# A change to a kernel

A Trainium2 kernel in raw Bass. Each change is traced through the code before it is run; then its result is given, and at the end why.

## The inputs

From the reference program:

~~~python
D_MODEL = 2048
BATCH = 1
SEQ = 256
DEPTH = 1
D_MIX = D_MODEL
C_CONV = D_MIX // 2
HEAD_DIM = 64
N_HEADS = (D_MIX - C_CONV) // HEAD_DIM
N_KV = 2
GROUP = N_HEADS // N_KV
ATTN_W = N_HEADS * HEAD_DIM
KV_W = N_KV * HEAD_DIM
CONV_WIDTH = 31
WINDOW = 128
BLOCK = 128
LN_EPS = 1e-5
NEG_INF = -1e30
DEEPNORM_ALPHA = (2 * DEPTH) ** 0.25
DEEPNORM_BETA = (8 * DEPTH) ** -0.25
SPLIT_SIZES = (C_CONV, C_CONV, C_CONV, ATTN_W, KV_W, KV_W, ATTN_W)
D_IN = sum(SPLIT_SIZES)
SPLIT_POINTS = tuple(int(p) for p in np.cumsum(SPLIT_SIZES)[:-1])
MEM_LEN = 256
EPS = 1e-6
NEG = -1e30
BIG = 1e30
NSA_HEADS = 8
NSA_KV_HEADS = 2
NSA_GROUP = NSA_HEADS // NSA_KV_HEADS
NSA_DK = 128
NSA_DV = 128
CMP_LEN = 32
CMP_STRIDE = 16
CMP_HIDDEN = 256
SEL_BLOCK = 64
SEL_TOP = 16
WINDOW_2 = 512
NSA_QBLOCK = 64
GLA_HEADS = 4
GLA_DK = 128
GLA_DV = 256
GLA_GATE_RANK = 16
GLA_GATE_NORM = 16.0
GLA_CHUNK = 64
D_MIX_2 = NSA_HEADS * NSA_DV + GLA_HEADS * GLA_DV
MEM_HEADS = 4
MEM_DH = 128
def setup_inputs(seed=0):
    out = dict(first_inputs(seed))
    for name, value in second_inputs(seed + 1).items():
        if name != "x":
            out[name + "_2"] = value
    return out
def setup_inputs(seed=0):
    import zlib
    import numpy as np
    out = dict(_drawn_inputs(seed))
    spreads = {}
    factors = {'b_in': 7.48,
     'conv_b': 6.968,
     'conv_ln_g': 2.712,
     'conv_ln_b': 8.0,
     'sinks': 8.0,
     'g_q_2': 2.92,
     'g_kc_2': 7.798,
     'g_ks_2': 5.559,
     'g_kw_2': 5.297,
     'b_gk_2': 3.714,
     'g_gla_out_2': 3.132,
     'g_cross_2': 8.0,
     'g_mem_2': 8.0,
     'g_cq_2': 8.0,
     'g_ck_2': 8.0,
     'g_ffn_2': 8.0}
    for name, (base, spread) in spreads.items():
        noise = np.random.default_rng([zlib.crc32(name.encode()), seed]).standard_normal(out[name].shape)
        drawn = base * np.exp(spread * noise) if base else spread * noise
        out[name] = jnp.asarray(drawn.astype(out[name].dtype))
    for name, factor in factors.items():
        out[name] = (out[name] * factor).astype(out[name].dtype)
    return out
~~~

## The kernel

This version passes the check below. Parts that the changes do not touch are left out, as marked.

~~~python
from contextlib import ExitStack
import concourse.bass as bass
from concourse import mybir
P = 128
ALU = mybir.AluOpType
ACT = mybir.ActivationFunctionType
F32 = mybir.dt.float32
F32R = mybir.dt.float32r
I32 = mybir.dt.int32
U8 = mybir.dt.uint8
AX_X = mybir.AxisListType.X
T = 256
TT = T // P
D = 2048
KT = D // P
NG = 512
# ... lines 17 to 25 left out
KVH = 2
# ... lines 27 to 29 left out
EPS = 1e-6
QH = 8
DK = 128
NCMP = (T - 32) // 16 + 1
CMP_LEN = 32
GH = 4
DV = 256
# ... lines 37 to 42 left out
def stack_kernel(nc, a, out):
    w_in, w_out, w_in2, w_out2 = a["w_in"][0], a["w_out"][0], a["w_in_2"][0], a["w_out_2"][0]
    groups = []
    def group(name, w, col, n, kt=KT, k0=0):
        groups.append(dict(name=name, w=w, col=col, n=n, kt=kt, k0=k0))
    for name, col, n in (("cv0", 0, 512), ("cg0", C, 512), ("cv1", 512, 512), ("cg1", C + 512, 512),
                         ("q0", 3 * C, 512), ("q1", 3 * C + 512, 512), ("kv", 4 * C, 256),
                         ("ga0", 2 * C, 512), ("ga1", 2 * C + 512, 512),
                         ("ag0", 4 * C + 256, 512), ("ag1", 4 * C + 768, 512)):
# ... lines 52 to 54 left out
    for name, col, n in (("ncmp", 1024, 512), ("nq0", 0, 512), ("nq1", 512, 512), ("nslc", 1536, 512),
                         ("nwin", 2048, 512), ("glq0", 2560, 280), ("lq1", 2840, 256),
                         ("lar0", 4632, 272), ("lk", 3096, 512), ("lv0", 3608, 512), ("lv1", 4120, 512),
                         ("lr1", 4904, 512), ("lr2", 5416, 256)):
# ... lines 59 to 67 left out
    for part, (g0, n) in enumerate(PARTS):
# ... lines 69 to 77 left out
    G = {g["name"]: g for g in groups}
# ... lines 79 to 99 left out
    with ExitStack() as ctx:
        def sem(name):
            return ctx.enter_context(nc.semaphore(name))
# ... lines 103 to 107 left out
        def put(name, kib, shape, dt=F32):
            return place(name, at0 + kib, shape, dt)
# ... lines 110 to 113 left out
        aH = put("aH", 80, [P, KT, T], F32R)
        aL = put("aL", 96, [P, KT, T], F32R)
# ... lines 116 to 125 left out
        ones = const("ones", [P, T])
        NCOL = 101
        cols = const("cols", [P, 165])
# ... lines 129 to 131 left out
        bias = const("bias", [P, 2, NG])
# ... lines 133 to 144 left out
        ps_m = [ctx.enter_context(nc.psum_tensor(f"ps_m{i}", [P, NG], F32)) for i in range(4)]
        s_raw = [sem(f"raw_landed{i}") for i in range(NRAW)]
        s_hi = sem("hi_ready")
        s_lo = sem("lo_ready")
        s_used = sem("steps_multiplied")
        s_direct = sem("direct_chunks_multiplied")
        s_free = [sem(f"pair{p}_evacuated") for p in range(2)]
# ... lines 152 to 156 left out
        s_xt = sem("transposed")
# ... lines 158 to 176 left out
        def pair_of(g):
            return g["i"] % 2
        def evacuated(e, g, later=None):
            e.wait_ge(s_free[pair_of(g)], TT * (g["i"] // 2 + 1) + plus(later, TT))
        def psum_ready(e, g, later=None):
            e.wait_ge(s_used, g["s0"] + g["ns"] + plus_steps(later))
# ... lines 183 to 193 left out
        def build_pe(pe, name, src, before=None, only=None, later=None):
            u0, n = builds[name]
            turn = UNITS_GU if name.startswith("gu") else 4
            for u in (range(n) if only is None else only):
                if u0 + u >= turn:
                    pe.wait_ge(s_xl, u0 + u - turn + 1 + plus(later, UNITS_GU))
                    if before is not None:
                        before(u)
                elif before is not None:
                    before(u)
                for k in range(2):
                    for t in range(TT):
                        last = pe.transpose(build_bank(name, u)[:, (2 * k + t) * P:(2 * k + t + 1) * P],
                                            src(2 * u + k, t), ident[:])
                last.then_inc(s_xt, 1)
        def build_act(act, name, dst, gain=None, before=None, only=None, later=None, offset=None):
            u0, n = builds[name]
            for u in (range(n) if only is None else only):
                act.wait_ge(s_xt, u0 + u + 1 + plus(later, UNITS_GU))
                if before is not None:
                    before(u)
                bank = build_bank(name, u)
                if gain is None:
                    act.copy(dst(2 * u, 2).rearrange("p k t -> p (k t)"), bank[:]).then_inc(s_xh, 1)
                else:
                    for k in range(2):
                        dst_k, src_k = dst(2 * u + k, 1).rearrange("p k t -> p (k t)"), bank[:, k * T:(k + 1) * T]
                        if offset is None:
                            last = act.activation(dst_k, src_k, ACT.Copy, scale=gain(2 * u + k))
                        else:
                            last = act.activation(dst_k, src_k, ACT.Identity, scale=gain(2 * u + k),
                                                  bias=offset(2 * u + k))
                    last.then_inc(s_xh, 1)
        def build_dve(dve, name, dst_hi, dst_lo, gain=None, only=None, later=None):
            u0, n = builds[name]
            for u in (range(n) if only is None else only):
                dve.wait_ge(s_xh, u0 + u + 1 + plus(later, UNITS_GU))
                bank = build_bank(name, u)
                if gain is None:
                    dve.tensor_tensor(dst_lo(2 * u, 2).rearrange("p k t -> p (k t)"), bank[:],
                                      dst_hi(2 * u, 2).rearrange("p k t -> p (k t)").bitcast(F32),
                                      ALU.subtract).then_inc(s_xl, 1)
                else:
                    for k in range(2):
                        last = dve.scalar_tensor_tensor(
                            out=dst_lo(2 * u + k, 1).rearrange("p k t -> p (k t)"), in0=bank[:, k * T:(k + 1) * T],
                            scalar=gain(2 * u + k), in1=dst_hi(2 * u + k, 1).rearrange("p k t -> p (k t)").bitcast(F32),
                            op0=ALU.mult, op1=ALU.subtract)
                    last.then_inc(s_xl, 1)
        def built(name, k_tiles_done):
            return builds[name][0] + k_tiles_done // 2
        def A(buf, k0=0):
# ... lines 246 to 251 stand in the diff
                pe.wait_ge(s_free[pair_of(g)], TT * (g["i"] // 2) + plus(later, TT))
            if before is not None:
                before(j)
            pe.wait_ge(s_hi, s + 1 + plus_steps(later))
            pe.wait_ge(s_lo, s + 1 + plus_steps(later))
            n = g["n"]
            for k in range(STEP):
                wh = step_view(hi, s)[:, k * n:(k + 1) * n]
                wl = step_view(lo, s)[:, k * n:(k + 1) * n]
                kk = STEP * j + k
                first, final = kk == 0, kk == g["kt"] - 1
                for t in range(TT):
                    dst = ps_g[pair_of(g)][t][:, :n]
                    xh = opH(kk, 1)[:, 0, t * P:(t + 1) * P]
                    xl = opL(kk, 1)[:, 0, t * P:(t + 1) * P]
                    pe.matmul(dst, xh, wh, start=first, stop=False)
                    pe.matmul(dst, xh, wl, start=False, stop=False)
                    last = pe.matmul(dst, xl, wh, start=False, stop=final)
            last.then_inc(s_used, 1)
# ... lines 271 to 277 left out
        def split_lo(dve, s, later=None):
# ... lines 279 to 283 left out
            dve.tensor_tensor(step_view(lo, s), raw_view(s), step_view(hi, s).bitcast(F32),
                              ALU.subtract).then_inc(s_lo, 1)
# ... lines 286 to 311 left out
        ycH = put("ycH", 136, [P, 8, T], F32R)
        ycL = put("ycL", 181.75, [P, 8, T], F32R)
# ... lines 314 to 316 left out
        CB, CLG, CLB, GM, GC, GME, GF, BGK, GQ, GKC, GKS, GKW, GCQ, GCK = (
            0, 8, 16, 24, 40, 56, 72, 88, 92, 93, 94, 95, 96, 97)
        GNS, GGL = 98, 99
# ... lines 320 to 353 left out
        yn = put("yn", 112, [P, TT, QH, DK])
        yg = put("yg", 120, [P, TT, GH, DV])
# ... lines 356 to 375 left out
        gb = put("gb", 164, [P, GH, T])
        nq = put("nq", 181.75, [P, TT, QH, DK])
        rl = put("rl", 181.75, [P, TT, 1024])
        vl = put("vl", 189.75, [P, TT, GH, DV])
        sS2 = put("sS2", 197.75, [P, 2, 3 * P])
        pT2 = put("pT2", 200.75, [P, 2, 3 * P])
        sT = put("sT", 197.75, [P, 3, GH, P])
        stg2 = put("stg2", 203.75, [P, TT, NG])
        E = [put(f"E{i}", 128 + 4 * i, [P, GH * T]) for i in range(2)]
        QK = [put(f"QK{i}", 148 + 4 * i, [P, GH * T]) for i in range(2)]
        off_bias = small_at["bias"]
        w_gk2 = put("w_gk2", off_bias, [16, 512])
        w_c2 = put("w_c2", off_bias + 2, [P, 2, 2, DK])
        gates = const("gates", [P, TT, 24])
        st2 = const("st2", [P, 160])
        HIDTV_CLEARED = 1
        gz = put("gz", 144, [P, GH * T])
# ... lines 393 to 398 stand in the diff
        mxc = st2[:, 112:128]
        rc = st2[:, 128:144]
        denc = st2[:, 144:160]
        var_ln = stat[:, 0:2]
# ... lines 403 to 406 left out
        ss_g = stat[:, 29:37]
        colq = stat[:, 37:38]
        mean_ln = stat[:, 38:40]
        ss_parts = stat[:, 29:33].rearrange("p (a t) -> p a t", a=2)
# ... lines 411 to 417 stand in the diff
        scr4 = put("scr4", 116, [P, TT, MH, DK])
        ocn = put("ocn", 116, [P, TT, MH, DK])
        ckT = put("ckT", 120, [P, MH, T])
        cqT = put("cqT", 124, [P, MH, T])
# ... lines 422 to 437 left out
        s_pt3 = sem("cross_probs_transposed")
        s_pTc3 = sem("cross_probs_T_ready")
        s_pv3 = sem("cross_pv")
# ... lines 441 to 446 stand in the diff
        s_p2 = sem("layer_two_small_weights_landed")
        s_t2 = sem("bank0_written")
        s_t2c = sem("bank0_copied")
# ... lines 450 to 466 left out
        s_yn2 = sem("pv2_normalized")
        s_z = sem("gate_z_parts")
# ... lines 469 to 474 left out
        s_goc = sem("gla_out_copied")
        s_y2n = sem("nsa_rows_ready")
        s_y2g = sem("gla_rows_ready")
# ... lines 478 to 484 left out
        def _(sp):
# ... lines 486 to 495 left out
            for c, ch in enumerate(chunks[:G["fg0"]["c0"]]):
                g = ch["group"]
                if g is not None and g["name"] == "w2o2" and c == g["c0"]:
                    sp.wait_ge(s_xl, built("y2", KT))
# ... lines 500 to 609 left out
        def _(pe):
            pe.wait_ge(s_pool, 2)
            def x_T(us):
                build_pe(pe, "x", lambda k, t: x[:, t, k * P:(k + 1) * P],
                         lambda u: pe.wait_ge(s_x[u // 2], 16), only=us)
            x_T([0, 1])
            def param_columns():
                pe.wait_ge(s_par, N_PAR)
                pe.wait_ge(s_xl, built("x", KT))
# ... lines 619 to 708 left out
            for g in groups[:11]:
                for j in range(g["ns"]):
                    gemm(pe, g, j, A(aH), A(aL),
                         (lambda j: pe.wait_ge(s_xl, built("x", 2 * j + 2))) if g["i"] == 0 else None)
# ... lines 713 to 742 left out
            def before_wo(g):
                def wait(j):
                    if g["name"] == "wo0":
                        if j == 0:
                            pe.wait_ge(s_ycl, 1)
                        if j >= 4:
# ... lines 749 to 760 stand in the diff
                build_pe(pe, "h", lambda k, t: x[:, t, k * P:(k + 1) * P],
                         lambda u: pe.wait_ge(s_xn, u + 1 if u < 2 else u // 2 + 2), only=us)
            h_T([0, 1])
            t2 = [0]
            def unit_begin(ready=None):
                if t2[0] >= 1:
                    pe.wait_ge(s_t2c, t2[0])
                if isinstance(ready, str):
                    evacuated(pe, G[ready])
                elif ready is not None:
                    pe.wait_ge(s_t2s, ready)
            def unit_end(last):
                last.then_inc(s_t2, 1)
                t2[0] += 1
# ... lines 775 to 783 left out
            def direct(n):
                i, c = divmod(n, 4)
                if n == 0:
                    pe.wait_ge(s_xl, built("h", KT))
# ... lines 788 to 804 left out
            def compressed_k():
                pe.wait_ge(s_p2, 48)
                pe.wait_ge(s_t2c, t2[0])
# ... lines 808 to 811 left out
            def compressed_v():
                pe.wait_ge(s_t2c, t2[0])
# ... lines 814 to 827 left out
            def cmp_pv(i):
                t, kv = i // KVH, i % KVH
                if i == 0:
                    pe.wait_ge(s_c2v, 2)
                    pe.wait_ge(s_t2c, t2[0])
# ... lines 833 to 836 left out
            def scores2(u):
                br, h = divmod(u, QH)
                kT_ = (ksT, kwT)[br]
                if u == 0:
                    pe.wait_ge(s_t2c, t2[0])
# ... lines 842 to 854 left out
            def pv2(u):
# ... lines 856 to 860 left out
                else:
                    pe.wait_ge(s_yn2, u)
# ... lines 863 to 879 left out
            def level_products(i):
                if i == 0:
                    pe.wait_ge(s_t2c, t2[0])
                    pe.wait_ge(s_yn2, 2 * QH)
                    pe.wait_ge(s_pTc2, 2 * QH)
                else:
                    pe.wait_ge(s_gQ, i)
                for h in range(TT if i < 8 else 1):
                    if i >= 1:
                        pe.wait_ge(s_gS, 2 * i + h)
                    for g_ in range(GH):
# ... lines 891 to 893 left out
                        elif i < 8:
                            l_ = r_ = QK[i % 2][:, o:o + P]
                        else:
                            l_, r_ = QK[i % 2][:, g_ * T:g_ * T + P], QK[i % 2][:, g_ * T + P:(g_ + 1) * T]
                        last = pe.matmul(ps_m[2 + h][:, g_ * P:(g_ + 1) * P], l_, r_, start=True, stop=True)
                    last.then_inc(s_gP, 1)
            def gla_out(i):
                t, hp = divmod(i, 2)
# ... lines 902 to 907 stand in the diff
                        last = pe.matmul(dst, sT[:, 0, h, :], vl[:, 0, h, :], start=True, stop=True)
                    else:
                        pe.matmul(dst, sT[:, 2, h, :], vl[:, 0, h, :], start=True, stop=False)
                        last = pe.matmul(dst, sT[:, 1, h, :], vl[:, 1, h, :], start=False, stop=True)
# ... lines 912 to 917 stand in the diff
                    gemm(pe, g, j, A(aH), A(aL),
                         (lambda j: pe.wait_ge(s_xl, built("h", 2 * j + 2))) if g["name"] == "ncmp" else None)
                    here = (g["name"], j)
                    if g["name"] == "ncmp" and j < 6:
# ... lines 922 to 925 left out
                    if here in compress_after:
                        direct(compress_after.index(here))
# ... lines 928 to 939 left out
                    if here == ("nwin", 0):
                        pe.wait_ge(s_t2c, t2[0])
# ... lines 942 to 958 left out
                    if here == ("lk", 1):
                        rows_T([stg2[:, t, 0:16] for t in range(TT)], "lar0")
# ... lines 961 to 967 left out
                        nsa_slot(g["s0"] + j - lq1)
                    i = g["s0"] + j - lq1
                    if i >= 31 and i < 49 and i % 2:
# ... lines 971 to 988 stand in the diff
                    u = g["s0"] + j - G["w2o2"]["s0"] - 4
                    if 0 <= u < 8:
                        build_pe(pe, "mem", lambda k, t: memn[:, t, k * P:(k + 1) * P],
                                 lambda u: pe.wait_ge(s_mem, 16), only=[u])
            def scores3(u):
                if u == 0:
                    pe.wait_ge(s_t2c, t2[0])
# ... lines 996 to 1027 left out
            for g in groups[32:35]:
                for j in range(g["ns"]):
                    op = (aH, aL) if g["name"] == "mq" else (mH, mL)
                    before = None
                    if g["name"] == "mk":
                        before = lambda j: pe.wait_ge(s_xl, built("mem", 2 * j + 2))
                    if g["name"] == "mq":
                        before = lambda j: pe.wait_ge(s_xl, built("hq", 2 * j + 2))
# ... lines 1036 to 1043 left out
                    if here == ("mq", 4):
                        pe.wait_ge(s_xl, built("hq", KT))
# ... lines 1046 to 1064 left out
            for g in groups[35:39]:
                for j in range(g["ns"]):
                    gemm(pe, g, j, A(ocH), A(ocL),
                         (lambda j: pe.wait_ge(s_xl, built("oc", 2 * j + 2))) if g["name"] == "co0" else None)
# ... lines 1069 to 1076 left out
            def gate_up(i, hidden=None, later=None):
                for g in (G[f"fg{i}"], G[f"fu{i}"]):
                    for j in range(g["ns"]):
                        gemm(pe, g, j, A(aH), A(aL),
                             (lambda j: pe.wait_ge(s_xl, built("hf", 2 * j + 2))) if g["name"] == "fg0" else None,
# ... lines 1082 to 1086 left out
            for part, (g0, n) in enumerate(PARTS):
# ... lines 1088 to 1091 left out
                with pe.Fori(0, 2) as it:
                    for i in range(2):
                        g = G[f"fd{part}{i}"]
                        for j in range(g["ns"]):
                            gemm(pe, g, j, A(guH), A(guL),
                                 (lambda j: pe.wait_ge(s_xl, built(f"gu{g0}", 2 * j + 2))) if i == 0 else None,
                                 (it, 2 * g["ns"]))
        @block.scalar
        def _(act):
# ... lines 1101 to 1119 left out
            def exps(u):
                act.wait_ge(s_sm, u + 1)
                act.activation(sS[:, u % 2, 0:P], sS[:, u % 2, 0:P], ACT.Exp, bias=mx[:, u, 0:1],
                               accum_out=den[:, u, 0:1])
                act.activation(sS[:, u % 2, P:], sS[:, u % 2, P:], ACT.Exp, bias=mx[:, u, 1:2],
                               accum_out=den[:, u, 1:2])
                act.activation(esk[:, u, :], mx[:, u, :], ACT.Exp, bias=sinks[:, u:u + 1]).then_inc(s_exp, 1)
# ... lines 1127 to 1139 left out
            for g in groups[:11]:
                for j in range(g["ns"]):
# ... lines 1142 to 1164 left out
                    if i == LNI + 2:
                        act.wait_ge(s_lnc, 2)
                        act.wait_ge(s_conv, conv_units)
                        act.activation(sq_sb[:], cT[:], ACT.Square).then_inc(s_lna, 1)
# ... lines 1169 to 1175 left out
                    if i == LNI + 6:
                        act.wait_ge(s_lnc, LNC_READ_SUMS + 2)
                        for c in range(8):
                            last = act.activation(cT[:, c, :], cT[:, c, :], ACT.Silu,
                                                  scale=cols[:, CLG + c:CLG + c + 1],
                                                  bias=cols[:, CLB + c:CLB + c + 1])
# ... lines 1182 to 1188 left out
                    if i == LNI + 8:
                        act.wait_ge(s_lnc, LNC_READ_SUMS + 3)
                        act.copy(ycH[:], cT[:]).then_inc(s_ych, 1)
# ... lines 1192 to 1206 left out
            def root(ap):
                act.wait_ge(s_var, roots[0] + 1)
                act.activation(ap, ap, ACT.Sqrt).then_inc(s_sqrt, 1)
                roots[0] += 1
            t2 = [0]
            def bank0(*copies):
                act.wait_ge(s_t2, t2[0] + 1)
                for out_, in_, scale in copies:
                    last = act.copy(out_, in_) if scale is None else act.activation(out_, in_, ACT.Copy, scale=scale)
                last.then_inc(s_t2c, 1)
                t2[0] += 1
            def col(c):
                return cols[:, c:c + 1]
# ... lines 1220 to 1222 left out
            def row_squares(part, c0, c1):
                act.wait_ge(s_xn, 4 + part)
                for t in range(TT):
                    if part or t:
                        act.wait_ge(s_act, 2 * part + t)
                    last = act.activation(sq_row[:, c0:c1], x[:, t, c0:c1], ACT.Square,
                                          accum_out=ss_parts[:, part, t:t + 1])
# ... lines 1230 to 1236 left out
            def cmp_exp():
                act.wait_ge(s_csm, 2)
                act.activation(pc[:, :, :, 0:NCMP].rearrange("p t h n -> p (t h) n"),
                               pc[:, :, :, 0:NCMP].rearrange("p t h n -> p (t h) n"), ACT.Exp).then_inc(s_cexp, 1)
            def exps2(u):
                act.wait_ge(s_sm2, u + 1)
                act.activation(sS2[:, u % 2, 0:P], sS2[:, u % 2, 0:P], ACT.Exp, bias=mx2[:, u, 0:1],
                               accum_out=den2[:, u, 0:1])
                act.activation(sS2[:, u % 2, P:], sS2[:, u % 2, P:], ACT.Exp, bias=mx2[:, u, 1:2],
                               accum_out=den2[:, u, 1:2]).then_inc(s_exp2, 1)
# ... lines 1247 to 1252 left out
                if i - 1 in nsa_units:
                    exps2(nsa_units[i - 1])
                if i - 3 in nsa_units:
                    probs2_copy(nsa_units[i - 3])
# ... lines 1257 to 1269 stand in the diff
                    split_hi(act, g["s0"] + j + LEAD)
                    here = (g["name"], j)
                    if g["name"] == "ncmp" and j < 6:
                        h_hi([j + 2])
                    if here == ("ncmp", 5):
                        row_squares(0, 0, 3 * NG)
                    if here == ("ncmp", 6):
                        row_squares(1, 3 * NG, D)
                        root(ss)
# ... lines 1279 to 1281 left out
                    if here == ("nq1", 1):
                        root(ss_q[:, 0])
# ... lines 1284 to 1288 left out
                    if here == ("nslc", 1):
                        root(ss_q[:, 1])
                        act.wait_ge(s_t2, t2[0] + 1)
                        act.activation(hidTk[:, :, 0:2 * NCMP],
                                       ps_m[0][:, 0:64].rearrange("p (a b) -> p a b", a=2)[:, :, 0:2 * NCMP],
                                       ACT.Silu).then_inc(s_t2c, 1)
# ... lines 1295 to 1308 left out
                    if here == ("nwin", 5):
                        act.wait_ge(s_c2v, HIDTV_CLEARED)
                        act.wait_ge(s_t2, t2[0] + 1)
# ... lines 1312 to 1316 left out
                        last.then_inc(s_t2c, 1)
# ... lines 1318 to 1324 left out
                    if here == ("lq1", 1):
                        evacuated(act, G["glq0"])
                        act.activation(gates[:], gates[:], ACT.Sigmoid).then_inc(s_gsig, 1)
                    if here == ("lq1", 3):
                        heads2(qlT, 0, float(DK) ** -0.5)
                    if here == ("lar0", 3):
                        heads2(qlT, 2, float(DK) ** -0.5)
                    if here == ("lk", 2):
                        bank0((aT[:], ps_m[0][0:16, 0:T], None))
                    if here == ("lk", 3):
                        for i in range(2):
                            act.wait_ge(s_t2, t2[0] + 1)
                            for h in (2 * i, 2 * i + 1):
                                last = act.activation(gz[:, h * T:(h + 1) * T], ps_m[0][:, (h % 2) * T:(h % 2 + 1) * T],
                                                      ACT.Identity, bias=col(BGK + h))
                            last.then_inc(s_t2c, 1)
                            t2[0] += 1
                    if here == ("lv0", 2):
                        heads2(klT, 0, None)
                        heads2(klT, 2, None)
# ... lines 1345 to 1365 stand in the diff
                for t in range(TT):
                    act.activation(scratch, src[:, t, :], ACT.Square, accum_out=sums[:, t:t + 1]).then_inc(s_sqs, 1)
                    act.wait_ge(s_sqs, count + t + 1)
            for g in groups[28:32]:
                for j in range(g["ns"]):
                    split_hi(act, g["s0"] + j + LEAD)
                    if g["name"] == "w2o0" and j in gla_units:
                        y2_hi(gla_units[j])
                    u = g["s0"] + j - G["w2o2"]["s0"] - 5
                    if 0 <= u < 8:
                        build_act(act, "mem", A(mH), lambda k: col(GME + k), only=[u])
                    if u == 0:
                        squares(memn, ss_m, sq_m[:], 0)
            build_act(act, "mem", A(mH), lambda k: col(GME + k), only=list(range(g["s0"] + 7 - G["w2o2"]["s0"] - 4, 8)))
            root(ss_m)
            evacuated(act, G["w2o3"])
            evacuated(act, G["w2o2"])
            def exps3(u):
                act.wait_ge(s_sm3, u + 1)
                for t in range(TT):
                    last = act.activation(sS3[:, u, t, :], ps_m[2 * (u % 2)][:, t * T:(t + 1) * T], ACT.Exp,
                                          bias=mx3[:, u, t:t + 1], accum_out=den3[:, u, t:t + 1])
# ... lines 1388 to 1424 left out
            def gate_up(i, hidden=None, at=None, later=None):
# ... lines 1426 to 1435 left out
                for j in range(8):
                    split_hi(act, G[f"fu{i}"]["s0"] + j + LEAD, later)
                    if j == 0:
# ... lines 1439 to 1443 left out
                        for t in range(TT):
                            act.activation(sg[:, t, :], ps_g[pair_of(g)][t][:], ACT.Silu, scale=ss_x3[:, t:t + 1]
                                           ).then_inc(s_free[pair_of(g)], 1)
# ... lines 1447 to 1460 left out
        def _(dve):
            def link(ins):
                n_dve[0] += 1
                ins.then_inc(s_dve, 1)
                dve.wait_ge(s_dve, n_dve[0])
            split_to = [0]
            def keep_up(p):
                for q in range(split_to[0], p + LEAD + 1):
                    split_lo(dve, q)
                    split_to[0] = q + 1
# ... lines 1471 to 1475 left out
            dve.tensor_copy(cols[:], ps_m[2][:, 0:165]).then_inc(s_colsb, 1)
# ... lines 1477 to 1490 left out
            def evac(g, dst):
                psum_ready(dve, g)
                b = bias_slot(dve, g["name"])
                for t in range(TT):
                    dve.tensor_tensor(dst(t), ps_g[pair_of(g)][t][:, :g["n"]], b, ALU.add
                                      ).then_inc(s_free[pair_of(g)], 1)
            def evac_stage(i, name):
# ... lines 1498 to 1504 left out
                for t in range(TT):
                    dve.tensor_tensor(stg[:, t, :], ps_g[pair_of(g)][t][:], b, ALU.add).then_inc(s_free[pair_of(g)], 1)
# ... lines 1507 to 1512 left out
            def conv(n):
                for half, k, c in conv_order[conv_at[0]:conv_at[0] + n]:
# ... lines 1515 to 1522 left out
                    if k == 0:
                        dve.tensor_scalar(cT[:, ct, :], src, w, cols[:, CB + ct:CB + ct + 1], ALU.mult,
                                          ALU.add).then_inc(s_conv, 1)
                    else:
                        dve.wait_ge(s_conv, i - 3)
                        dve.scalar_tensor_tensor(out=cT[:, ct, :], in0=src, scalar=w, in1=cT[:, ct, :],
                                                 op0=ALU.mult, op1=ALU.add).then_inc(s_conv, 1)
# ... lines 1530 to 1556 left out
            def layer_norm_sum(i):
                dve.wait_ge(s_lns, i + 1)
                if i == 0:
                    dve.tensor_scalar(mean_sb[:], ps_m[1][:, 0:T], 1.0 / C, None, ALU.mult).then_inc(s_lnc, 1)
                    dve.wait_ge(s_lnc, 1)
                    dve.tensor_tensor(cT[:], cT[:], mean_sb[:].unsqueeze(1).to_broadcast([P, 8, T]),
                                      ALU.subtract).then_inc(s_lnc, 1)
                else:
                    dve.tensor_scalar(rstd_sb[:], ps_m[1][:, 0:T], 1.0 / C, LN_EPS, ALU.mult,
                                      ALU.add).then_inc(s_lnc, 1)
# ... lines 1567 to 1644 left out
            for j in range(4):
# ... lines 1646 to 1656 left out
                for t in range(TT):
                    dve.tensor_tensor(x[:, t, c], x[:, t, c], ps_g[pair_of(g)][t][:], ALU.add
                                      ).then_inc(s_free[pair_of(g)], 1)
# ... lines 1660 to 1672 left out
            def variance(ap, n, eps=EPS):
                dve.tensor_scalar(ap, ap, 1.0 / n, eps, ALU.mult, ALU.add).then_inc(s_var, 1)
# ... lines 1675 to 1708 left out
            def take(g, t, dst, a0, a1):
                return dve.tensor_scalar(dst, ps_g[pair_of(g)][t][:, a0:a1], r2[:, t:t + 1], None, ALU.mult)
            def evac_rows(name, dst, a0=0, a1=None):
                g = G[name]
                psum_ready(dve, g)
                for t in range(TT):
                    take(g, t, dst(t), a0, a1 or g["n"]).then_inc(s_free[pair_of(g)], 1)
                evacuated(dve, g)
            def head_squares(rows, scratch, sums):
                link(dve.tensor_tensor(scratch, rows, rows, ALU.mult))
                link(dve.tensor_reduce(sums, scratch, AX_X, ALU.add))
            def q_rows(i):
                evac_rows(f"nq{i}", lambda t: nq[:, t, 4 * i:4 * i + 4, :].rearrange("p h d -> p (h d)"))
                rows = nq[:, :, 4 * i:4 * i + 4, :]
# ... lines 1723 to 1731 left out
            def kv_rows(i, name, v_):
                g = G[name]
                psum_ready(dve, g)
                for t in range(TT):
                    take(g, t, stg2[:, t, 0:T], 0, T)
                    take(g, t, v_[:, t, :], T, 2 * T).then_inc(s_free[pair_of(g)], 1)
                evacuated(dve, g)
                rows = stg2[:, :, 0:T].rearrange("p t (h d) -> p t h d", h=KVH)
# ... lines 1740 to 1754 left out
            dve.wait_ge(s_t2c, 2)
# ... lines 1756 to 1791 left out
            dve.tensor_tensor(pcv, pcv, mxc.unsqueeze(2).to_broadcast([P, TT * QH, NCMP]), ALU.subtract).then_inc(s_csm, 1)
# ... lines 1793 to 1798 left out
            dve.tensor_tensor(pcv, pcv, rc.unsqueeze(2).to_broadcast([P, TT * QH, NCMP]), ALU.mult).then_inc(s_t2s, 1)
            keep_up(G["glq0"]["s0"])
            dve.wait_ge(s_t2c, 9)
# ... lines 1802 to 1812 left out
            dve.wait_ge(s_t2c, 12)
            for t in range(TT):
# ... lines 1815 to 1817 left out
                last.then_inc(s_free[pair_of(g)], 1)
            evacuated(dve, g)
            def softmax2(u):
# ... lines 1821 to 1827 left out
                dve.tensor_reduce(mx2[:, u, 1:2], sS2[:, u % 2, P:], AX_X, ALU.max, negate=True).then_inc(s_sm2, 1)
            def normalize2(u):
# ... lines 1830 to 1832 left out
                link(dve.tensor_tensor(rden2[:, u, :], rden2[:, u, :], gates[:, :, 3 * h + 1 + br], ALU.mult))
                if br == 1:
                    dve.wait_ge(s_yn2, u - QH + 1)
                for t in range(TT):
                    last = dve.scalar_tensor_tensor(out=yn[:, t, h, :], in0=ps_m[1][:, t * DK:(t + 1) * DK],
                                                    scalar=rden2[:, u, t:t + 1], in1=yn[:, t, h, :], op0=ALU.mult,
                                                    op1=ALU.add)
                last.then_inc(s_yn2, 1)
            for i in range(4):
# ... lines 1842 to 1847 left out
                dve.wait_ge(s_cpv, i + 1)
                gt = gates[:, t, :].rearrange("p (h b) -> p h b", b=3)[:, 4 * kv:4 * kv + 4, 0:1]
                dve.tensor_tensor(yn[:, t, 4 * kv:4 * kv + 4, :], ps_m[1][:].rearrange("p (h d) -> p h d", h=4),
                                  gt.to_broadcast([P, 4, DK]), ALU.mult).then_inc(s_cyn, 1)
# ... lines 1852 to 1867 stand in the diff
                if i == 16:
                    dve.wait_ge(s_t2c, 14)
                    g = G["lar0"]
                    psum_ready(dve, g)
                    for t in range(TT):
                        take(g, t, stg2[:, t, 0:16], 0, 16)
                        take(g, t, rl[:, t, 0:T], 16, 16 + T).then_inc(s_free[pair_of(g)], 1)
                    evacuated(dve, g)
                if i == 24:
                    dve.wait_ge(s_t2c, 15)
                    evac_rows("lk", lambda t: stg2[:, t, :])
            dve.wait_ge(s_yn2, 2 * QH)
            gbf = gb[:].rearrange("p h t -> p (h t)")
# ... lines 1881 to 1885 left out
            def level_diff(i):
# ... lines 1887 to 1891 left out
                dve.tensor_tensor(e_[:, :, 1, :], b_[:, :, 1, :], ref, ALU.subtract).then_inc(s_gE, 1)
# ... lines 1893 to 1900 left out
            def level_take(i):
                for h in range(TT if i < 8 else 1):
# ... lines 1903 to 1906 left out
                    else:
                        l = LEVELS if i == 0 else LEVELS - i
                        dve.wait_ge(s_gS, 2 * i + h + 1)
                        dve.copy_predicated(sT[:, h], lmask[:, l, :].unsqueeze(1).to_broadcast([P, GH, P]), src
                                            ).then_inc(s_gS, 1)
            keep_up(lq1 + 31)
            dve.wait_ge(s_t2c, 19)
# ... lines 1914 to 1918 left out
            for i in range(1, 9):
# ... lines 1920 to 1922 left out
                    dve.wait_ge(s_gQ, i)
                    level_diff(i + 2)
                keep_up(lq1 + 31 + 2 * i)
# ... lines 1926 to 1951 stand in the diff
                dve.wait_ge(s_go, i + 1)
# ... lines 1953 to 1969 stand in the diff
            for j in gla_units:
                keep_up(G["w2o0"]["s0"] + j)
                y2_lo(gla_units[j])
            def residual(name, later=None):
                g = G[name]
                j = int(name[-1])
                psum_ready(dve, g, later)
                for t in range(TT):
                    c = x[:, t, bass.ds(j * NG + plus(later, 2 * NG), NG)]
                    dve.tensor_tensor(c, c, ps_g[pair_of(g)][t][:], ALU.add).then_inc(s_free[pair_of(g)], 1)
            def mem_units(us):
                build_dve(dve, "mem", A(mH), A(mL), lambda k: cols[:, GME + k:GME + k + 1], only=us)
# ... lines 1982 to 2003 left out
            def cross_rows(name, scale, dst, sums, scratch, rooted_at):
                g = G[name]
                psum_ready(dve, g)
                for t in range(TT):
                    dve.tensor_scalar(dst[:, t].rearrange("p h d -> p (h d)"), ps_g[pair_of(g)][t][:], scale[:, t:t + 1],
                                      None, ALU.mult).then_inc(s_free[pair_of(g)], 1)
# ... lines 2010 to 2014 left out
                dve.tensor_tensor(dst[:], dst[:], sums.rearrange("p (t h) -> p t h", t=TT).unsqueeze(3).to_broadcast(
                    [P, TT, MH, DK]), ALU.mult).then_inc(s_ckr, 1)
# ... lines 2017 to 2027 left out
            for t in range(TT):
                dve.tensor_scalar(cvn[:, t, :], ps_g[pair_of(g)][t][:], ss_m[:, t:t + 1], None,
                                  ALU.mult).then_inc(s_free[pair_of(g)], 1)
# ... lines 2031 to 2051 left out
            def gate_up(i, hidden=None, at=None, later=None):
# ... lines 2053 to 2065 left out
                if hidden is not None:
                    dve.wait_ge(s_xt, built(f"gu{hidden}", 4) + plus(later, UNITS_GU))
                elif i >= 1:
                    dve.wait_ge(s_xt, built(f"gu{i - 1}", 4))
                for t in range(TT):
                    dve.scalar_tensor_tensor(out=hn[:, t, :], in0=ps_g[pair_of(g)][t][:], scalar=ss_x3[:, t:t + 1],
                                             in1=sg[:, t, :], op0=ALU.mult, op1=ALU.mult
                                             ).then_inc(s_free[pair_of(g)], 1)
# ... lines 2074 to 2103 left out
~~~

## The check

Each version is built for the chip and then run in the instruction-level simulator with its race detector on. The run must end, and the outputs must be finite and agree with the reference within bounds. A version can fail by a data race, a semaphore race, a deadlock, NaN or inf, wrong values, a read of memory that it has not written, or a refusal by the build. The simulator fills memory that was never written with NaN and refuses most reads of bytes that still belong to an earlier tile. The race detector takes semaphore waits and drains, with what follows from them, as order. Queue order serves between TensorE's matmuls and transposes, except in the row-tile case below; on another engine it does not order a compute instruction's write after an earlier compute instruction's read, whatever the distance. It also counts as data races, when nothing orders them, two engines on one PSUM bank and 32-partition quadrant, reads included; two matmuls from different row tiles of one tiling mode into one bank and quadrant; and two Pool instructions in which different Q7 cores both read or both write the same 16 partitions, the cores being counted from each operand's start partition. A wait on an engine's compute instruction covers its earlier compute instructions. Most reads of SBUF or PSUM bytes last written under another tensor's name are refused, padding included.

## Change 1, to the kernel above

~~~diff
--- before.py
+++ after.py
@@ -246,6 +246,10 @@
             return lambda k, n: buf[:, k0 + k:k0 + k + n, :]
         def A_at(buf, k0):
             return lambda k, n: buf[:, bass.ds(k0 + k, n), :]
+        def y2_hi_at(k, n):
+            return y2H[:, k:k + n, :] if k < 8 else aH[:, k:k + n, :]
+        def y2_lo_at(k, n):
+            return y2L[:, k:k + n, :] if k < 8 else aL[:, k:k + n, :]
         def gemm(pe, g, j, opH, opL, before=None, later=None):
             s = g["s0"] + j
             if j == 0 and g["i"] >= 2:
@@ -393,6 +397,8 @@
         sq_row = put("sq_row", 181.75, [P, D])
         sq_c = put("sq_c", 127, [2 * NCMP, DK])
         sc8 = put("sc8", 128, [P, TT, GH, DV])
+        y2H = put("y2H", 112, [P, 8, T], F32R)
+        y2L = put("y2L", 197.75, [P, 8, T], F32R)
         mx2, den2 = st2[:, 0:32].rearrange("p (u t) -> p u t", t=2), st2[:, 32:64].rearrange("p (u t) -> p u t", t=2)
         rden2 = st2[:, 64:96].rearrange("p (u t) -> p u t", t=2)
         ss_n = st2[:, 96:112]
@@ -411,7 +417,7 @@
         memn = put("memn", 128, [P, TT, D])
         mH = put("mH", 144, [P, KT, T], F32R)
         mL = put("mL", 181.75, [P, KT, T], F32R)
-        sq_m = put("sq_m", 112, [P, D])
+        sq_m = put("sq_m", 120, [P, D])
         ckn = put("ckn", 197.75, [P, TT, MH, DK])
         cvn = put("cvn", 201.75, [P, TT, MH * DK])
         cqn = put("cqn", 112, [P, TT, MH, DK])
@@ -441,6 +447,8 @@
         s_on = sem("cross_normalized")
         s_sqs = sem("squares_scratch")
         s_ffs = sem("ffn_scale_ready")
+        s_nsq = sem("nsa_row_squares_summed")
+        s_gsq = sem("gla_row_squares_summed")
         sq_f = put("sq_f", 136, [P, D])
         s_var = sem("variances")
         s_sqrt = sem("square_roots")
@@ -749,12 +757,12 @@
                             pe.wait_ge(s_xl, built("yattn", 2 * (j - 4) + 2))
                 return wait
             def y_operand(conv, attn):
-                return lambda k, n: conv[:, k:k + n, :] if k < 8 else attn[:, k:k + n, :]
+                return lambda k, n: conv[:, k:k + n, :] if k < 8 else attn[:, k - 8:k - 8 + n, :]
             for g in groups[11:15]:
                 for j in range(g["ns"]):
                     if (g["name"], j) == ("wo0", 4):
                         build_pe(pe, "yattn", lambda k, t: q_sb[:, t, k * P:(k + 1) * P], before_y)
-                    gemm(pe, g, j, y_operand(ycH, aH), y_operand(ycL, aL), before_wo(g))
+                    gemm(pe, g, j, y_operand(ycH, aH[:, 8:]), y_operand(ycL, aL[:, 8:]), before_wo(g))
                     if g["name"] == "wo0" and j < 3:
                         attn_slot(32 + j)
             def h_T(us):
@@ -902,6 +910,7 @@
                 pe.wait_ge(s_gS, 18)
                 if i >= 2:
                     pe.wait_ge(s_goc, i - 1)
+                    pe.wait_ge(s_gsq, i - 1)
                 for h in (2 * hp, 2 * hp + 1):
                     dst = ps_m[2 + i % 2][:, (h % 2) * DV:(h % 2 + 1) * DV]
                     if t == 0:
@@ -912,6 +921,15 @@
                 last.then_inc(s_go, 1)
             def stg_heads(h, ready):
                 rows_T([stg2[:, t, hh * DK:(hh + 1) * DK] for hh in (h, h + 1) for t in range(TT)], ready)
+            def y2_src(k, t):
+                return yn[:, t, k, :] if k < 8 else yg[:, t, (k - 8) // 2, (k % 2) * P:(k % 2 + 1) * P]
+            def before_y2(u):
+                if u == 0:
+                    pe.wait_ge(s_goc, 4)
+                    pe.wait_ge(s_gsq, 4)
+                    pe.wait_ge(s_y2n, 1)
+                if u == 4:
+                    pe.wait_ge(s_y2g, 1)
             lq1 = G["lq1"]["s0"]
             for g in groups[15:28]:
                 for j in range(g["ns"]):
@@ -971,18 +989,11 @@
                         level_products((i - 31) // 2)
                     if g["name"] == "lr2" and 1 <= j <= 4:
                         gla_out(j - 1)
-            def y2_src(k, t):
-                return yn[:, t, k, :] if k < 8 else yg[:, t, (k - 8) // 2, (k % 2) * P:(k % 2 + 1) * P]
-            def before_y2(u):
-                if u == 0:
-                    pe.wait_ge(s_goc, 4)
-                    pe.wait_ge(s_y2n, 1)
-                if u == 4:
-                    pe.wait_ge(s_y2g, 1)
-            build_pe(pe, "y2", y2_src, before_y2, only=range(0, 4))
+                    if here == ("lr2", 6):
+                        build_pe(pe, "y2", y2_src, before_y2, only=range(0, 4))
             for g in groups[28:32]:
                 for j in range(g["ns"]):
-                    gemm(pe, g, j, A(aH), A(aL),
+                    gemm(pe, g, j, y_operand(y2H, aH[:, 8:]), y_operand(y2L, aL[:, 8:]),
                          (lambda j: pe.wait_ge(s_xl, built("y2", 2 * j + 2))) if g["name"] == "w2o0" else None)
                     if g["name"] == "w2o0" and j in gla_units:
                         build_pe(pe, "y2", y2_src, before_y2, only=gla_units[j])
@@ -1257,13 +1268,36 @@
             def level_exp(i):
                 act.wait_ge(s_gE, i)
                 act.activation(E[i % 2][:], E[i % 2][:], ACT.Exp, scale=1.0 / 16.0).then_inc(s_gX, 1)
-            def log_sigmoid():
-                act.wait_ge(s_t2c, t2[0])
-                act.activation(QK[1][:], gz[:], ACT.Abs).then_inc(s_z, 1)
-                act.wait_ge(s_z, 1)
-                act.activation(QK[1][:], QK[1][:], ACT.Exp, scale=-1.0).then_inc(s_z, 1)
-                act.wait_ge(s_z, 2)
-                act.activation(QK[1][:], QK[1][:], ACT.Ln, bias=1.0).then_inc(s_z, 1)
+            def log_sigmoid(part):
+                if part == 0:
+                    act.wait_ge(s_t2c, t2[0])
+                    act.activation(QK[1][:], gz[:], ACT.Abs).then_inc(s_z, 1)
+                elif part == 1:
+                    act.wait_ge(s_z, 1)
+                    act.activation(QK[1][:], QK[1][:], ACT.Exp, scale=-1.0).then_inc(s_z, 1)
+                else:
+                    act.wait_ge(s_z, 2)
+                    act.activation(QK[1][:], QK[1][:], ACT.Ln, bias=1.0).then_inc(s_z, 1)
+            def nsa_squares(n):
+                t, h = divmod(n, QH)
+                if n == 0:
+                    act.wait_ge(s_yn2, 2 * QH)
+                    act.wait_ge(s_t2c, t2[0])
+                if n == QH:
+                    act.wait_ge(s_nsq, 1)
+                last = act.activation(stg2[:, h // 4, (h % 4) * DK:(h % 4 + 1) * DK], yn[:, t, h, :], ACT.Square,
+                                      accum_out=ss_n[:, n:n + 1])
+                if h == QH - 1:
+                    last.then_inc(s_nsq, 1)
+            def gla_squares(i):
+                t, hp = divmod(i, 2)
+                act.wait_ge(s_goc, i + 1)
+                for h in range(2):
+                    last = act.activation(sc8[:, t, 2 * hp + h, :], ps_m[2 + i % 2][:, h * DV:(h + 1) * DV], ACT.Square,
+                                          accum_out=ss_g[:, 4 * t + 2 * hp + h:4 * t + 2 * hp + h + 1])
+                last.then_inc(s_gsq, 1)
+            def y2_hi(us):
+                build_act(act, "y2", y2_hi_at, lambda k: col(GNS) if k < 8 else col(GGL + k % 2), only=us)
             lq1 = G["lq1"]["s0"]
             for g in groups[15:28]:
                 for j in range(g["ns"]):
@@ -1345,21 +1379,27 @@
                     if g["s0"] + j >= lq1:
                         nsa_slot(g["s0"] + j - lq1)
                     i = g["s0"] + j - lq1
-                    if i == 27:
-                        log_sigmoid()
+                    if i in (21, 23, 26):
+                        log_sigmoid((21, 23, 26).index(i))
                     if i >= 32 and i <= 46 and i % 2 == 0:
                         level_exp((i - 30) // 2)
-                    if here == ("lr2", 0):
+                    if 32 <= i < 40:
+                        nsa_squares(2 * (i - 32))
+                        nsa_squares(2 * (i - 32) + 1)
+                    if i == 47:
+                        root(ss_n)
+                    if here == ("lr2", 1):
                         evacuated(act, G["lr1"])
                         evacuated(act, G["lar0"])
                         act.activation(rl[:, :, 0:768], rl[:, :, 0:768], ACT.Silu)
-                    if here == ("lr2", 1):
-                        root(ss_n)
-            root(ss_g)
+                    if g["name"] == "lr2" and 2 <= j <= 5:
+                        gla_squares(j - 2)
+                    if here == ("lr2", 6):
+                        root(ss_g)
+                    if here == ("lr2", 7):
+                        act.wait_ge(s_xt, built("y2", 8))
+                        y2_hi(range(0, 4))
             act.wait_ge(s_used, G["w2o0"]["s0"])
-            def y2_hi(us):
-                build_act(act, "y2", A(aH), lambda k: col(GNS) if k < 8 else col(GGL + k % 2), only=us)
-            y2_hi(range(0, 4))
             evacuated(act, G["lr2"])
             act.activation(rl[:, :, 768:], rl[:, :, 768:], ACT.Silu).then_inc(s_rl, 1)
             def squares(src, sums, scratch, count):
@@ -1852,16 +1892,17 @@
             dve.wait_ge(s_cyn, 4)
             for i in range(4, 31):
                 keep_up(lq1 + i)
-                if i == 29:
-                    dve.wait_ge(s_z, 3)
-                    link(dve.scalar_tensor_tensor(out=gz[:], in0=gz[:], scalar=0.0, in1=QK[1][:], op0=ALU.min, op1=ALU.subtract))
-                    for h in range(GH):
-                        last = dve.tensor_tensor_scan(gb[:, h, :], ones[:], gz[:, h * T:(h + 1) * T], 0.0, ALU.mult, ALU.add)
-                    link(last)
                 if i - 5 in nsa_units:
                     normalize2(nsa_units[i - 5])
                 if i in nsa_units:
                     softmax2(nsa_units[i])
+                if i == 28:
+                    dve.wait_ge(s_z, 3)
+                    link(dve.scalar_tensor_tensor(out=gz[:], in0=gz[:], scalar=0.0, in1=QK[1][:], op0=ALU.min, op1=ALU.subtract))
+                if i in (29, 30):
+                    for h in (2 * i - 58, 2 * i - 57):
+                        last = dve.tensor_tensor_scan(gb[:, h, :], ones[:], gz[:, h * T:(h + 1) * T], 0.0, ALU.mult, ALU.add)
+                    link(last)
                 if i == 8:
                     dve.wait_ge(s_t2c, 13)
                     evac_rows("lq1", lambda t: stg2[:, t, 0:T])
@@ -1926,26 +1967,20 @@
                 level_take(i)
                 if i == 1:
                     evac_rows("lv0", lambda t: vl[:, t, 0:2, :].rearrange("p h v -> p (h v)"))
-                if i in (2, 3):
-                    t = i - 2
-                    rows = yn[:, t].rearrange("p h d -> p (h d)")
-                    sq_n = stg2[:].rearrange("p t n -> p (t n)")
-                    link(dve.tensor_tensor(sq_n, rows, rows, ALU.mult))
-                    link(dve.tensor_reduce(ss_n[:, 8 * t:8 * t + 8], sq_n.rearrange("p (h d) -> p h d", h=QH), AX_X,
-                                           ALU.add))
-                    if t == TT - 1:
-                        variance(ss_n, DK)
+                if i == 6:
+                    dve.wait_ge(s_nsq, 2)
+                    variance(ss_n, DK)
                 if i == 5:
                     evac_rows("lv1", lambda t: vl[:, t, 2:4, :].rearrange("p h v -> p (h v)"))
-                if i == 8:
-                    g = G["lr1"]
-                    psum_ready(dve, g)
-                    for t in range(TT):
-                        take(g, t, rl[:, t, T:T + NG], 0, NG).then_inc(s_free[pair_of(g)], 1)
-                    evacuated(dve, g)
             rooted(ss_n)
             dve.tensor_tensor(yn[:], yn[:], ss_n.rearrange("p (t h) -> p t h", t=TT).unsqueeze(3).to_broadcast(
                 [P, TT, QH, DK]), ALU.mult).then_inc(s_y2n, 1)
+            keep_up(G["lr2"]["s0"])
+            g = G["lr1"]
+            psum_ready(dve, g)
+            for t in range(TT):
+                take(g, t, rl[:, t, T:T + NG], 0, NG).then_inc(s_free[pair_of(g)], 1)
+            evacuated(dve, g)
             for i in range(4):
                 t, hp = divmod(i, 2)
                 keep_up(G["lr2"]["s0"] + 2 + i)
@@ -1953,17 +1988,17 @@
                 dve.tensor_copy(yg[:, t, 2 * hp:2 * hp + 2, :].rearrange("p h v -> p (h v)"), ps_m[2 + i % 2][:]
                                 ).then_inc(s_goc, 1)
             dve.wait_ge(s_goc, 4)
-            head_squares(yg[:], sc8[:], ss_g.rearrange("p (t h) -> p t h", t=TT))
+            dve.wait_ge(s_gsq, 4)
             variance(ss_g, DV)
             keep_up(G["lr2"]["s0"] + 7)
-            evac_rows("lr2", lambda t: rl[:, t, 768:])
-            def y2_lo(us):
-                build_dve(dve, "y2", A(aH), A(aL),
-                          lambda k: cols[:, GNS:GNS + 1] if k < 8 else cols[:, GGL + k % 2:GGL + k % 2 + 1], only=us)
-            y2_lo(range(0, 4))
             rooted(ss_g)
             link(dve.tensor_tensor(yg[:], yg[:], ss_g.rearrange("p (t h) -> p t h", t=TT).unsqueeze(3).to_broadcast(
                 [P, TT, GH, DV]), ALU.mult))
+            def y2_lo(us):
+                build_dve(dve, "y2", y2_hi_at, y2_lo_at,
+                          lambda k: cols[:, GNS:GNS + 1] if k < 8 else cols[:, GGL + k % 2:GGL + k % 2 + 1], only=us)
+            y2_lo(range(0, 4))
+            evac_rows("lr2", lambda t: rl[:, t, 768:])
             dve.wait_ge(s_rl, 1)
             dve.tensor_tensor(yg[:].rearrange("p t h v -> p t (h v)"), yg[:].rearrange("p t h v -> p t (h v)"),
                               rl[:], ALU.mult).then_inc(s_y2g, 1)
~~~

### Trace

1. The hunks in order.
   - Outer scope: `y2_hi_at` and `y2_lo_at` pick y2H/y2L for k<8 and aH/aL otherwise.
   - New buffers: y2H at 112 and y2L at 197.75, 8 KiB each. `sq_m` moves from 112 to 120.
   - New semaphores `s_nsq` and `s_gsq`.
   - PE: `y_operand` indexes `k - 8`, with `aH[:, 8:]` passed. `gla_out` also waits `s_gsq`. The transposes of the first four y2 units move into lr2 j=6, and w2o* reads y2H/aH.
   - ACT: `log_sigmoid` is split over i=21, 23, 26. `nsa_squares` (scratch stg2) and `gla_squares` (scratch sc8) are new. The `rl` Silu moves to lr2 j=1, the roots move, and `y2_hi` of units 0-3 moves to lr2 j=7.
   - DVE: gate sums move to i=28..30, the squares are removed, the lr1 evacuation moves after `s_y2n`, and `y2_lo` moves after the yg scale.

2. Operand indexing. For wo0, k=8 read `aH[:, 8:9]`; now it is `aH[:, 8:][:, 0:1]`, and k=15 gives index 7: the same bytes. For w2o0, k=0..7 reads y2H and k=8 reads aH tile 8. `y2_hi_at(8,1)` writes aH tile 8. Writer and reader agree in every unit 0..7.

3. y2H (112..120) lies exactly on yn (2·8·128·4 = 8 KiB at 112). Could ACT overwrite yn before all of it is transposed? Unit 0 holds only k=0,1, but `act.wait_ge(s_xt, built("y2", 8))` waits for u0+4, so all 16 transposes of yn are complete. The DVE scaling of yn precedes them through `s_y2n`, and `nsa_squares` read yn before `s_nsq` 2, which DVE waits for at level 6. Nothing reads yn later.

4. y2L spans 197.75..205.75. It covers sS2, pT2 and sT (to 203.75) and half of stg2 (203.75..207.75). DVE's `y2_lo` comes after its `s_go` waits up to 4, so PE is done with sT; `s_yn2` 16 retired the pT2 readers; `s_nsq` 2 retired ACT's scratch writes into stg2. Later, mL ends at 181.75+16 = 197.75, touching but not overlapping. ckn and cvn are written from mk/mv PSUM, after w2o3 has multiplied.

5. `sq_m` at 120..128 covers yg. ACT reaches `squares(memn…)` after the units 4..7 builds, each of which waited `s_xt`, so yg's transposes are finished. At 112 it would have hit y2H, still read by w2o2 and w2o3; the move fits. ckT and cqT later reuse the bytes, and `squares` waits `s_sqs` for its own writes.

6. `nsa_squares`. n=0 gives t=0, h=0, column 0; n=8 waits `s_nsq` 1 before reusing stg2; n=15 writes column 15 and sets `s_nsq` to 2. i=32..39 gives pairs 0..15, complete. Is stg2 still wanted at i=32? The lk rows are evacuated at DVE i=24, transposed, and taken by ACT through `heads2(klT…)` at lv0 j=2, i=26, behind `s_t2`. The old DVE user of stg2 was removed. Layout (t h) matches `ss_n.rearrange("p (t h)…")`.

7. `gla_squares(i)` reads bank 2+i%2 after `s_goc` i+1, so DVE's copy from that bank is over. PE's `gla_out(i)` for i=2 waits `s_goc` 1 and `s_gsq` 1, and for i=3 waits 2 and 2. DVE reads the bank again only behind `s_go`. The Trainium skill's PSUM page says any two engines on one bank and quadrant collide, reads included; these waits separate them, and `before_y2` waits both at 4 before the transposes. sc8 over E0/E1 is safe, since every level operation on DVE precedes `s_goc` 1. Column 4t+2hp+h runs 0..7 in ss_g.

8. Deadlock around lr2. DVE at level 8 needs ACT's i=47 split, issued before `root(ss_n)`; that root needs the variance from level 6, already issued. DVE then does y2n, `keep_up(lr2+0)` and the lr1 evacuation, for which ACT at j=1 waits after its own split. DVE i=0 needs ACT's j=2 split, issued before `gla_squares(0)`; i=1 needs j=3, after `s_goc` 1; i=3 needs j=5, after `s_goc` 3. PE reaches `gla_out(3)` at j=4 needing `s_gsq` 2 from ACT j=3. No ring so far.

9. The tail. DVE waits `s_gsq` 4 (ACT j=5), issues the variance, then `keep_up(lr2+7)`, needing ACT's j=7 split; ACT passes j=6 because that variance is issued. PE at j=6 builds with `s_goc` 4, `s_gsq` 4, `s_y2n` 1, none depending on ACT j=7. ACT j=7 then sees `s_xt`; `y2_lo` follows `s_xh`, then the lr2 evacuation, which ACT awaits only after `y2_hi`. aH tiles 8..15 are written after `act.wait_ge(s_used, G["w2o0"]["s0"])`, which stayed.

10. lr1 is evacuated later. lr2 (index 27) shares its pair with lv1 (25), taken at level 5; w2o0 (28) shares with lr1 and waits `s_free`. Both are satisfied. The Silu at j=1 sits behind `evacuated(act, G["lr1"])`.

11. The gate sums. gz is written at lk j=3, i=19, and part 0 at i=21 waits `s_t2c`; parts 1 and 2 wait `s_z` 1 and 2; DVE at i=28 waits 3. The scans take h=0,1 at i=29 and 2,3 at i=30, after the linked gz update. QK[1] (152..156) is now written six steps earlier; whether an unprinted buffer lives there at i=21 cannot be seen. Printed names leave it free.

12. Banks of the y2 build: ps_m[2] and ps_m[3] are closed by `s_gsq`. Any ACT reader of ps_m[0] precedes those same ACT instructions, and DVE's readers precede `s_y2n`. Later units wait `s_xl`.

13. Weighing: no printed line leaves an access unordered or a wait unmet. The riskiest new access is ACT's y2H write over yn, closed by the `s_xt` wait on `built("y2", 8)`. The residual risk is the earlier QK[1] write against unseen placements. The forecast is that the version runs to the end with matching outputs.

Verdict before the run: it passes the check (chance of passing: 82 in 100).

### Result

The version passed the check. It also gave the right result on a Trainium2 chip.

## Why change 1 passed

A near version failed with a data race:

~~~text
RaceCondition: Single-core race (core 0)
READ(y2H_139) without proper synchronization with prior op WRITE(sq_m_144) which is Activation instruction #518, but this READ is only synchronized with Activation instructions through #514.
Prior Instruction I-9278 : ACT Activation wait:S[squares_scratch]>=1 out=[dt.float32@sq_m_144_set:[[2048, 128], [1, 2048]], dt.float32@stat_68_set+41:[[64, 128], [1, 1]]] in=[dt.float32@memn_141_set+2048:[[4096, 128], [1, 2048]], 0, 1, 0] func=ActivationFunctionType.Square  update:S[squares_scratch]++1
[cut]
~~~

From that version to this one:

~~~diff
--- before.py
+++ after.py
@@ -418,5 +418,5 @@
         mH = put("mH", 144, [P, KT, T], F32R)
         mL = put("mL", 181.75, [P, KT, T], F32R)
-        sq_m = put("sq_m", 112, [P, D])
+        sq_m = put("sq_m", 120, [P, D])
         ckn = put("ckn", 197.75, [P, TT, MH, DK])
         cvn = put("cvn", 201.75, [P, TT, MH * DK])
~~~

The place where it could most easily have broken is the new operand y2H: `put("y2H", 112, [P, 8, T], F32R)` holds 8·256·4 = 8 KiB per partition, at offsets 112 to 120 KiB. The old scratch `sq_m` (2048·4 = 8 KiB) stood at 112. That suited the earlier kernel, where yn at 112 was dead by then. Now w2o0 to w2o3 all read y2H for k < 8, while ACT issues `squares(memn, ss_m, sq_m[:], 0)` at `u == 0`, that is at j = 5 of w2o2, with w2o3 still to multiply.

The line that keeps it right is `sq_m = put("sq_m", 120, [P, D])`. The scratch then covers 120 to 128, exactly yg. yg's last readers are the transposes of units 4 to 7; ACT waits `s_xt` in `build_act` for them before it reaches `squares`.

The near version differs only in that line. Its message names an ACT Square writing sq_m from memn and a READ of y2H ordered with ACT only through #514, before #518. The reader is likely a w2o3 matmul; its engine is not printed. The deciding rule, from the check and the message, is that overlapping accesses by two engines, at least one of them a write, must be ordered by semaphore waits or drains.

The trace in hindsight. The forecast was right. Step 5 decided it: it placed `sq_m` over yg, named the transposes that retire yg, and said that at 112 it "would have hit y2H, still read by w2o2 and w2o3", the near version's fault. Step 13 ranked y2H over yn as riskiest; step 3 closes that one correctly.

One clause of step 5 is too wide. With two k-tiles to a step, w2o2 reads y2H only at j = 0 to 3, and ACT reaches `squares` only after the first mem transposes, which PE issues after j = 4 of w2o2. At 112 the scratch could therefore hit only w2o3's reads. The step's conclusion stands.

Step 5 rests on left-out lines for the contents of `gla_units`, step 11 for placements near QK[1] at 152, step 12 for `build_bank`. The pass settles step 11's doubt about the earlier QK[1] write and step 12's bank question for the simulator; the chip run shows the right result there too. The near version on a chip is not run.

To carry over. When a change places a longer-lived operand on bytes that were dead before, list every later scratch buffer at those bytes. Check that each first write waits for the operand's last reader, and for a scratch that is moved away, check the last reader of its new bytes.
